# A change to a kernel

A Trainium2 kernel in raw Bass. Each change is traced through the code before it is run; then its result is given, and at the end why.

## The inputs

From the reference program:

~~~python
D_MODEL = 1024
BATCH = 1
SEQ = 256
DEPTH = 1
DEC_BATCH = 8
DEC_SEQ = 4
PAST_LEN = 2048
PAGE_SIZE = 128
D_MIX = D_MODEL
W_RWKV = D_MIX // 2
N_R = 64
H_R = W_RWKV // N_R
LORA_W = D_MODEL // 16
LORA_A = D_MODEL // 16
LORA_G = D_MODEL // 8
R_PROJ = 3 * W_RWKV + LORA_W + LORA_A + LORA_G
GN_EPS = 64e-5
W_GDN = D_MIX - W_RWKV
D_G = 128
H_G = W_GDN // D_G
GDN_CONV_DIM = 3 * W_GDN
CONV_W = 4
G_PROJ = GDN_CONV_DIM + W_GDN + 2 * H_G
P_TOT = R_PROJ + G_PROJ
GDN_CHUNK = 64
N_MEM = 256
H_X = 4
D_X = D_MODEL // H_X
N_EXPERTS = 32
TOP_K = 4
D_FF = D_MODEL
SWIGLU_LIMIT = 7.0
SWIGLU_ALPHA = 1.702
MOE_BLOCK = 128
RMS_EPS = 1e-6
kernel_name = 'hymba_rwkv7_gdn_memx_moe_step'
F32 = jnp.float32
~~~

The reference program's inputs, by name, type and shape:

~~~text
x_prompt: float32 [1, 256, 1024]
x_sample: float32 [8, 4, 1024]
mem_prompt: float32 [1, 256, 1024]
state_rwkv: float32 [1, 8, 8, 64, 64]
state_rwkv_shift: float32 [1, 8, 1792]
state_gdn: float32 [1, 8, 4, 128, 128]
state_gdn_conv: float32 [1, 8, 3, 1536]
cache_mem_k: float32 [1, 8, 256, 4, 256]
cache_mem_v: float32 [1, 8, 256, 4, 256]
norm_mix: float32 [1, 1024]
w_in: float32 [1, 1024, 3848]
mu_shift: float32 [1, 1792]
w0: float32 [1, 512]
w2_decay: float32 [1, 64, 512]
a0: float32 [1, 512]
a2_iclr: float32 [1, 64, 512]
g2_gate: float32 [1, 128, 512]
k_k: float32 [1, 512]
k_a: float32 [1, 512]
r_k: float32 [1, 8, 64]
lnx_w: float32 [1, 512]
lnx_b: float32 [1, 512]
conv_w: float32 [1, 4, 1536]
a_log: float32 [1, 4]
dt_bias: float32 [1, 4]
gdn_norm_w: float32 [1, 128]
w_out: float32 [1, 1024, 1024]
norm_cross: float32 [1, 1024]
norm_mem: float32 [1, 1024]
wq_x: float32 [1, 1024, 1024]
wk_x: float32 [1, 1024, 1024]
wv_x: float32 [1, 1024, 1024]
wo_x: float32 [1, 1024, 1024]
norm_ffn: float32 [1, 1024]
router_w: float32 [1, 1024, 32]
router_b: float32 [1, 32]
w1_e: float32 [1, 32, 1024, 2048]
b1_e: float32 [1, 32, 2048]
w2_e: float32 [1, 32, 1024, 1024]
b2_e: float32 [1, 32, 1024]
final_norm: float32 [1024]
~~~

## The kernel

This version passes the check below. Parts that the changes do not touch are left out, as marked.

~~~python
from contextlib import ExitStack
import concourse.bass as bass
from concourse import mybir
F32 = mybir.dt.float32
I32 = mybir.dt.int32
ALU = mybir.AluOpType
ACT = mybir.ActivationFunctionType
AXX = mybir.AxisListType.X
P = 128
D = 1024
KC = D // P
TP, NB, TS = 256, 8, 4
NS = NB * TS
T = TP + NS
TILES = [(0, P), (P, P), (TP, NS)]
HR, NR = 8, 64
HG, DG = 4, 128
PAIRS = HR * NR // P
# ... lines 19 to 29 left out
NM = 256
HX, DX = 4, 256
NE, TOPK = 32, 4
# ... lines 33 to 40 left out
        self.sem, self.n = sem, 0
# ... lines 42 to 45 left out
    def step(self, eng, ins):
        self.inc(ins)
        eng.wait_ge(self.sem, self.n)
# ... lines 49 to 65 left out
        def sb(st, name, shape, dt=F32, side="left"):
            return st.enter_context(nc.sbuf_tensor(name, shape, dt, side=side))
        ps = outer.enter_context(nc.psum_tensor("ps", [P, 8, 512], F32))
        ident = sb(outer, "ident", [P, P])
        ones = sb(outer, "ones", [P, P])
        x = sb(outer, "x", [P, 3, D])
        g8 = sb(outer, "g8", [P, 4, KC])
        stat = sb(outer, "stat", [P, 3, 4])
# ... lines 74 to 78 left out
                turned = sem("turned")
# ... lines 80 to 125 left out
        self.nc, self.a, self.outer, self.sb = nc, a, outer, sb
    def start(self):
        sem = semaphores(self.nc, self.outer, "ah")
# ... lines 129 to 141 left out
    st = ExitStack()
# ... lines 143 to 146 left out
        m.kvb, m.stat = kvb, stat
# ... lines 148 to 159 left out
    m.stri = sb(st, "stri", [P, P])
# ... lines 161 to 169 left out
    m.gate = sb(st, "gate", [P, PAIRS, T])
# ... lines 171 to 193 left out
        sem = semaphores(nc, states, "st")
# ... lines 195 to 210 left out
        self.kind, self.i, self.group, self.at, self.n = kind, i, group, at, n
# ... lines 212 to 215 left out
        at = 0
# ... lines 217 to 230 left out
        sem = semaphores(nc, st, "in")
        lvl, tri, tr64, tr4, stri, head64, blk4, bm4 = m.lvl, m.tri, m.tr64, m.tr4, m.stri, m.head64, m.blk4, m.bm4
        vec, sc, xm = m.vec, m.sc, m.xm
        hT = m.yT
# ... lines 235 to 238 left out
        row, shr, cvr = rc[0:1 + NB, 0:R_PROJ], rc[0:NB, 0:R_PROJ], rc[0:NB * NJ, R_PROJ:]
        memx = rc[:, 0:2 * D].rearrange("p (i d) -> p i d", i=2)
        junk = m.hTm[:, :, :].rearrange("p c n -> p (c n)").rearrange("p (i n) -> p i n", i=2)
        stat = m.stat
# ... lines 243 to 321 left out
        pairs = range(PAIRS)
# ... lines 323 to 326 left out
        turned, turned_ok = sem("turned"), sem("turned_ok")
# ... lines 328 to 332 left out
        rows_t, moved, stored = sem("rows_t"), sem("moved"), sem("stored")
        bt, x_ok, ex, ln, gs, gc, gm_ok, egc = (sem(n) for n in ("bt", "x", "ex", "ln", "gs", "gc", "gm", "egc"))
# ... lines 335 to 908 left out
def over(ap, n, at=1):
    v = ap.unsqueeze(at)
    shape = list(v.shape)
    shape[at] = n
    return v.broadcast_to(shape)
def invert(nc, sb, ps, ident, m, name, flats, groups):
    with ExitStack() as st:
        sem = semaphores(nc, st, name)
# ... lines 917 to 937 left out
        bank = {q: i % 8 for i, q in enumerate(order)}
# ... lines 939 to 1004 left out
        self.nc, self.ident, self.ps, self.hTm, self.kT, self.vtm = nc, ident, ps, hTm, kT, vtm
# ... lines 1006 to 1008 left out
        self.summed, self.kept = sem("kv_sum"), sem("kv_kept")
        self.stored = [sem(f"kv_out{j}") for j in range(2)]
# ... lines 1011 to 1053 left out
def sample_step(nc, a, out, sb, ps, ident, ones, m):
    with ExitStack() as st:
        sem = semaphores(nc, st, "sa")
# ... lines 1057 to 1086 left out
        turned, kept, picked = sem("turned"), [sem("kept_v"), sem("kept_a")], sem("picked")
        r_ok, r0_ok, zg_ok, vm_ok, small, ug_ok, un_ok, ym, um_ok, ugm_ok = (
            sem(n) for n in ("r", "r0", "zg", "vm", "small", "ug", "un", "ym", "um", "ugm"))
        upd, upd_ok, gst, faded, gst_ok, back, back_ok = (
            sem(n) for n in ("upd", "upd_ok", "gst", "faded", "gst_ok", "back", "back_ok"))
        dch = Count(sem("dve"))
        with nc.Block() as block:
# ... lines 1094 to 1129 left out
            def _(pe):
# ... lines 1131 to 1185 left out
                for j in range(2):
                    for e in range(NB):
                        for h in range(HG):
                            at = 256 * e + NS * (HG * j + h)
# ... lines 1190 to 1331 left out
            def _(act):
                act.wait_ge(dd, 1)
                nc.scalar.activation(dt[:, :], dt[:, :], ACT.Exp).then_inc(de, 1)
# ... lines 1335 to 1356 left out
def prompt_chunks(nc, out, sb, ps, ident, ones, m):
    with ExitStack() as st:
        sem = semaphores(nc, st, "pc")
# ... lines 1360 to 1373 left out
        with ExitStack() as s1:
# ... lines 1375 to 1386 left out
            with nc.Block() as block:
# ... lines 1388 to 1438 left out
                def _(dve):
                    for q in by_dve:
# ... lines 1441 to 1460 left out
                        else:
                            u = PAIRS * q[1]
                            dst = mb if q[0] == "mb" else mk
                            nc.vector.tensor_tensor(dst[:, u:u + PAIRS], b.rearrange("p (u j t) -> p u j t", u=PAIRS, j=2),
                                                    over(m.tr64h[:, :, :], PAIRS), ALU.mult).then_inc(v_done, 1)
                @block.scalar
                def _(act):
                    def turn(q):
# ... lines 1469 to 1477 left out
                        if q[0] in ("bt", "at"):
                            dst = be_tm if q[0] == "bt" else ka_tm
# ... lines 1480 to 1484 left out
                    for i in range(2):
                        nc.scalar.activation(dt[:, 4 * i:4 * i + 4], dt[:, 4 * i:4 * i + 4], ACT.Exp).then_inc(de, 1)
# ... lines 1487 to 1622 left out
        turned, kept, stored = (sem(n) for n in ("turned2", "kept", "stored"))
        with nc.Block() as block:
# ... lines 1625 to 1636 left out
            def _(sp):
                sp.dma_start(out[4][0, 0].rearrange("h k v -> k h v"), ss[:, :, :]).then_inc(stored, 16)
                sp.wait_ge(kept, 1)
                sp.dma_start(out[2][0, 0].rearrange("(q h) v k -> (h v) q k", h=2), rr[:, :, :]).then_inc(stored, 16)
                sp.wait_ge(stored, 32)
# ... lines 1642 to 1645 left out
def read_out(nc, sb, ps, ident, eps, m, ahead):
    with ExitStack() as st:
        sem = semaphores(nc, st, "ro")
# ... lines 1649 to 1652 left out
        zeroed, v_ok, root, spread, turned, kept = (sem(n) for n in ("zeroed", "var", "root", "spread", "turned", "kept"))
# ... lines 1654 to 1657 left out
        with nc.Block() as block:
# ... lines 1659 to 1669 left out
            def _(act):
                act.wait_ge(v_ok, 1)
                nc.scalar.activation(mom[:, 2, :], mom[:, 1, :], ACT.Sqrt, bias=eps[:, 1:2], scale=1.0 / NR).then_inc(
# ... lines 1673 to 1679 left out
            def _(dve):
# ... lines 1681 to 1691 left out
                nc.vector.tensor_tensor(y[:, 0:16, :], y[:, 0:16, :], over(mom[:, 2, 0:16], NR, 2), ALU.mult).then_inc(
# ... lines 1693 to 1700 left out
                nc.vector.tensor_tensor(g[:, :, :], g[:, :, :], over(mom[:, 3, 0:9], DG, 2), ALU.mult).then_inc(gok, 1)
# ... lines 1702 to 1751 left out
def project_add(nc, sb, ps, ident, x, yT, wt, w_in, name, load):
    with ExitStack() as st:
        sem = semaphores(nc, st, name)
        summed, part_ok = sem("summed"), sem("part_ok")
        part = sb(st, f"{name}_p", [P, DX])
        tiles = [(i, half) for half in range(2) for i in range(2)]
        with nc.Block() as block:
# ... lines 1759 to 1762 left out
            def _(pe):
                def prompt(k):
                    i, half = tiles[k]
                    pe.wait_ge(w_in[half], 16)
# ... lines 1767 to 1770 left out
                    ins.then_inc(summed, 1)
                for k in range(3):
                    prompt(k)
                for c in range(KC):
                    for j in range(4):
                        ins = nc.tensor.matmul(ps[NS * j:NS * j + NS, 4, 0:DX], yT[:, c, TP:T],
                                               wt[:, c, DX * j:DX * j + DX], start=(c == 0), stop=(c == KC - 1),
                                               tile_position=(0, NS * j))
                ins.then_inc(summed, 1)
# ... lines 1780 to 1784 left out
                ins.then_inc(summed, 1)
            @block.scalar
            def _(act):
                act.wait_ge(summed, 4)
                nc.scalar.copy(part[:, :], ps[:, 4, 0:DX]).then_inc(part_ok, 1)
            @block.vector
            def _(dve):
                for k, (i, half) in enumerate(tiles):
                    dve.wait_ge(summed, k + 1 + (k == 3))
                    v = x[:, i, 512 * half:512 * half + 512]
                    nc.vector.tensor_tensor(v, v, ps[:, k, :], ALU.add)
                dve.wait_ge(summed, 6)
                v = x[:NS, 2, :].rearrange("p (h d) -> p h d", h=2)
                nc.vector.tensor_tensor(v, v, ps[:NS, 5:7, :], ALU.add)
def attention(nc, a, out, ahead, sb, ps, ident, ones, x, g8, stat, eps, norm_stage, kT, vtm):
    with ExitStack() as st:
        sem = semaphores(nc, st, "at")
        h_tm = sb(st, "ah_tm", [P, 3, D])
        hT = sb(st, "ahT", [P, KC, T])
# ... lines 1804 to 1812 left out
        with ExitStack() as s1:
            sem = semaphores(nc, s1, "q")
            summed = sem("q_sum")
            with nc.Block() as block:
# ... lines 1817 to 1823 left out
                def _(pe):
                    pe.wait_ge(ahead.wq_in, 16)
                    for n in range(KC):
# ... lines 1827 to 1829 left out
                        ins.then_inc(summed, 1)
                @block.scalar
                def _(act):
                    for n in range(KC):
                        act.wait_ge(summed, n + 1)
# ... lines 1835 to 1838 left out
def prompt_attention(nc, sb, ps, ident, qT, kT, v, oT):
    with ExitStack() as st:
        sem = semaphores(nc, st, "pa")
# ... lines 1842 to 1844 left out
        s_done, mx_ok, e_ok, n_ok, turned, t_ok, o_done, d = (
            sem(n) for n in ("scores", "max", "exp", "norm", "turned", "t_ok", "o_done", "chain"))
        ch = Count(d)
        with nc.Block() as block:
# ... lines 1849 to 1873 left out
            def _(dve):
# ... lines 1875 to 1878 left out
                for h in range(HX):
                    dve.wait_ge(e_ok, 2 * h + 2)
                    ch.step(dve, nc.vector.reciprocal(mx[:, 2, 2 * h:2 * h + 2], mx[:, 1, 2 * h:2 * h + 2]))
                    nc.vector.tensor_tensor(pr[:, 2 * h:2 * h + 2, :], pr[:, 2 * h:2 * h + 2, :],
                                            over(mx[:, 2, 2 * h:2 * h + 2], NM, 2), ALU.mult).then_inc(n_ok, 1)
# ... lines 1884 to 1887 left out
            def _(act):
                for u in range(8):
                    act.wait_ge(mx_ok, u // 2 + 1)
                    nc.scalar.activation(pr[:, u, :], ps[:, u // 2, NM * (u % 2):NM * (u % 2) + NM], ACT.Exp,
                                         bias=mx[:, 0, u:u + 1], accum_out=mx[:, 1, u:u + 1]).then_inc(e_ok, 1)
# ... lines 1893 to 1898 left out
        sem = semaphores(nc, st, "ca")
# ... lines 1900 to 1915 left out
def sample_attention(nc, sb, ps, ident, qT, oT, cache):
    with ExitStack() as st:
        sem = semaphores(nc, st, "sx")
# ... lines 1919 to 1925 left out
        zeroed, q_ok, turned, kt_v, kt_a, s_done, mx_ok, e_ok, p_ok, pt_done, pm_ok, o_done, o_ok, ot_done = (
            sem(n) for n in ("zeroed", "q_ok", "turned", "kt_v", "kt_a", "s_done", "mx_ok", "e_ok", "p_ok", "pt_done",
                             "pm_ok", "o_done", "o_ok", "ot_done"))
        ch = Count(sem("chain"))
        with nc.Block() as block:
# ... lines 1931 to 1947 left out
            def _(pe):
                def scores(b):
                    pe.wait_ge(kt_v, 2 * b + 2)
                    pe.wait_ge(kt_a, 2 * b + 2)
                    for dc in range(2):
                        for h in range(HX):
                            n, r = 2 * h + dc, slice(NS * h, NS * h + NS)
                            ins = nc.tensor.matmul(ps[r, 0, 0:NM], qm[:, n, b, :], kbT[:, b % 2, n, :],
                                                   start=(b == 0 and dc == 0), stop=(b == NB - 1 and dc == 1),
                                                   tile_position=(0, NS * h))
# ... lines 1958 to 1979 left out
                for b in range(NB):
                    pe.wait_ge(v_in[b % NV], 16 * (b // NV + 1))
                    for mt in range(2):
                        for h in range(HX):
                            r = slice(NS * h, NS * h + NS)
                            ins = nc.tensor.matmul(ps[r, 2, 0:DX], pm[:, mt, b, r], cache.v[b % NV][:, mt, DX * h:DX * h + DX],
                                                   start=(b == 0 and mt == 0), stop=(b == NB - 1 and mt == 1),
                                                   tile_position=(0, NS * h))
# ... lines 1988 to 2023 left out
            def _(act):
# ... lines 2025 to 2027 left out
                nc.scalar.activation(pr[:, :], ps[:, 0, 0:NM], ACT.Exp, bias=mx[:, 0:1], accum_out=mx[:, 1:2]).then_inc(
                    e_ok, 1)
                act.wait_ge(o_done, NB)
                nc.scalar.copy(os_[:, :], ps[:, 2, 0:DX]).then_inc(o_ok, 1)
CAP = 64
# ... lines 2033 to 2041 left out
def experts(nc, a, out, ahead, sb, ps, ident, ones, x, g8, stat, eps, norm_stage):
    with ExitStack() as st:
        sem = semaphores(nc, st, "mo")
# ... lines 2045 to 2051 left out
        code = sb(st, "code", [P, 3, NE])
        gate = sb(st, "gate_e", [P, 3, NE])
        tab = sb(st, "tab", [1, LIST + 2], I32)
# ... lines 2055 to 2061 stand in the diff
            for h in range(2):
                sp.dma_start(w2[:, h].unsqueeze(1), w2_d[h][:, 0:1]).then_inc(w2_in[h], 16)
# ... lines 2064 to 2071 stand in the diff
        off = sb(st, "off", [P, 2, 3])
        xe = sb(st, "xe", [P, 512])
        xeT = sb(st, "xeT", [P, 2, HK, CAP])
# ... lines 2075 to 2078 left out
        b1_in = [sem(f"b1_in{s}") for s in range(2)]
        w1_half, w2_half = sem("w1_half"), sem("w2_half")
        w1_done, cmb_done, gath_done, xt_done, gt_done, at_done, w2_done = (
            sem(n) for n in ("w1_done", "cmb_done", "gath_done", "xt_done", "gt_done", "at_done", "w2_done"))
# ... lines 2083 to 2092 stand in the diff
        with nc.Block() as block:
# ... lines 2094 to 2100 stand in the diff
                    e = expert(k)
                    for h in range(2):
                        sp.wait_ge((w2_half, w2_done)[h], k)
                        sp.dma_start(w2[:, h].unsqueeze(1), w2_d[h][:, e]).then_inc(w2_in[h], 16)
                more = sp.value_load(tab[0:1, LIST:LIST + 1], min_val=NE // 2 - 1, max_val=LIST // 2 - 2)
                for s in range(2):
                    load_b1(slice(s, s + 1), s)
                with sp.Fori(0, more) as i:
                    for s in range(2):
                        k = 2 * i + s
                        e = expert(k + 2)
                        for h in range(2):
                            sp.wait_ge((w1_half, w1_done)[h], k + 1)
                            sp.dma_start(w1[s][h].unsqueeze(1), w1_d[h][:, e]).then_inc(w1_in[s][h], 16)
                            if h == 0:
                                load_b1(e, s)
                        load_w2(k + 1)
# ... lines 2118 to 2128 stand in the diff
                nc.gpsimd.memset(y[:, :], 0.0).then_inc(y_ok, 1)
                nc.gpsimd.memset(gT[:, 0:2, :], 0.0).then_inc(gt_ok, 1)
                zero_dead(nc, st)
            @block.tensor
            def _(pe):
                def gather():
                    for i, (t0, n) in enumerate(TILES):
                        for half in range(2):
                            ins = nc.tensor.matmul(ps[CAP * half:CAP * half + CAP, 3, :], sel[:n, i, :],
                                                   h_tm[:n, i, 512 * half:512 * half + 512], start=(i == 0),
                                                   stop=(i == 2))
                    ins.then_inc(gath_done, 1)
                def turn_x():
                    for c in range(HK):
# ... lines 2143 to 2151 stand in the diff
                gather()
                pe.wait_ge(xe_ok, 1)
                turn_x()
                with pe.Fori(0, pairs) as j:
                    for s in range(2):
# ... lines 2157 to 2167 stand in the diff
                                for g in range(2):
                                    for half in range(2):
                                        c0 = D * g + 512 * half
                                        ins = nc.tensor.matmul(ps[CAP * half:CAP * half + CAP, g, :], xeT[:, h, c, :],
# ... lines 2172 to 2177 left out
                        pe.wait_ge(gt_ok, k + 1)
# ... lines 2179 to 2181 left out
                        pe.wait_ge(add_ok, 3 * k + 2)
# ... lines 2183 to 2186 left out
                        for c in range(HK):
                            ins = nc.tensor.transpose(ps[:, 5, P * c:P * c + P], hl[:, c::HK], ident[:])
# ... lines 2189 to 2197 stand in the diff
                        for h in range(2):
                            pe.wait_ge(w2_in[h], 16 * k + 16)
                            for c in range(HK):
                                for half in range(2):
                                    ins = nc.tensor.matmul(ps[CAP * half:CAP * half + CAP, 2, :], actT[:, c, h, :],
                                                           w2[:, h, c, 512 * half:512 * half + 512],
                                                           start=(h == 0 and c == 0), stop=(h == 1 and c == HK - 1))
                            if h == 0:
                                ins.then_inc(w2_half, 1)
                        ins.then_inc(w2_done, 1)
# ... lines 2208 to 2215 stand in the diff
                    nc.scalar.copy(xe[:, :], ps[:, 3, :]).then_inc(xe_ok, 1)
                pairs = count_of(act)
                act.wait_ge(gath_done, 1)
                take_x()
                with act.Fori(0, pairs) as j:
                    for s in range(2):
# ... lines 2222 to 2226 left out
                        act.wait_ge(at_done, k + 1)
                        nc.scalar.copy(th[:, :], ps[:, 5, :]).then_inc(at_ok, 1)
# ... lines 2229 to 2248 stand in the diff
                                            over(gfx[:, :, :].rearrange("p h c -> p c h"), CAP, 3),
                                            ALU.mult).then_inc(xT_ok, 1)
                def offset(w, e, k, steps):
                    nc.vector.tensor_scalar(off[:, w, :], code[:, :, e].rearrange("p i o -> p (i o)"), base[:, k], None,
# ... lines 2253 to 2265 stand in the diff
                offset(0, slice(0, 1), slice(0, 1), 1)
                select(0)
                weigh(slice(0, 1))
                dve.wait_ge(gath_done, 1)
                offset(1, slice(1, 2), slice(1, 2), 2)
# ... lines 2271 to 2273 left out
                with dve.Fori(0, pairs) as j:
                    for s in range(2):
# ... lines 2276 to 2279 left out
                        dve.wait_ge(cmb_done, 3 * k + 1)
# ... lines 2281 to 2287 left out
                        dve.wait_ge(cmb_done, 3 * k + 2)
                        add(1, 6)
                        dve.wait_ge(xt_done, k + 2)
                        turned_x()
# ... lines 2292 to 2316 stand in the diff
        rw = sb(st, "rw", [P, KC, NE])
        rb = sb(st, "rb", [P, NE])
        b2 = sb(st, "b2", [NE, D])
        lg = sb(st, "lg", [P, 3, NE])
        mask = sb(st, "mask", [P, 3, NE])
        onei = sb(st, "onei", [P, NE])
        top = sb(st, "top", [P, 3, 8])
        idx = sb(st, "idx", [P, 3, 8], mybir.dt.uint32)
# ... lines 2325 to 2336 stand in the diff
            def _(sp):
                sp.dma_start(rw[:, :, :], a["router_w"][0].rearrange("(p c) e -> p c e", c=KC)).then_inc(loaded, 16)
                sp.dma_start(rb[:, :], a["router_b"][0].partition_broadcast(P)).then_inc(loaded, 16)
                sp.dma_start(b2[:, :], a["b2_e"][0]).then_inc(loaded, 16)
# ... lines 2341 to 2344 left out
            def _(pool):
                def step(ins):
                    pool_c.step(pool, ins)
# ... lines 2348 to 2371 stand in the diff
                                           start=(j == 0), stop=(j == 2))
                for j, (t0, n) in enumerate(TILES):
                    ins = nc.tensor.transpose(ps[:NE, 7, t0:t0 + n], gate[:n, j, :], ident[:n, :n])
                ins.then_inc(turned, 1)
                pe.wait_ge(made, 2)
                nc.tensor.matmul(ps[:, 0, 0:1], stri[:], q[:, Q_OVER:Q_OVER + 1], start=True, stop=True)
                nc.tensor.matmul(ps[:, 0, 1:2], ones[:], q[:, Q_OVER:Q_OVER + 1], start=True, stop=True).then_inc(
                    turned, 1)
# ... lines 2380 to 2439 stand in the diff
                dve.wait_ge(turned, 2)
# ... lines 2441 to 2450 left out
                d.step(dve, nc.vector.tensor_scalar(q[:, 7:8], q[:, Q_POS + 1:Q_POS + 2], 0.5, NE / 2 + 0.25, ALU.mult,
                                                    ALU.add))
                nc.vector.tensor_copy(tab[0:1, LIST + 1:LIST + 2], q[0:1, 7:8])
                nc.vector.tensor_scalar(tab[0:1, LIST:LIST + 1], q[0:1, 7:8], 1.0, None, ALU.subtract)
                dve.wait_ge(turned, 3)
# ... lines 2456 to 2465 stand in the diff
        'norm_cross', 'norm_mem', 'wq_x', 'wk_x', 'wv_x', 'wo_x',
        'norm_ffn', 'router_w', 'router_b', 'w1_e', 'b1_e', 'w2_e', 'b2_e', 'final_norm']
_OUTS = [(1, TP, D), (NB, TS, D),
         (1, 1, HR, NR, NR), (1, 1, R_PROJ), (1, 1, HG, DG, DG), (1, 1, CW - 1, CONV),
         (1, 1, NM, HX, DX), (1, 1, NM, HX, DX),
# ... lines 2471 to 2477 left out
    arrays, ins, outs = {}, {}, []
# ... lines 2479 to 2481 left out
        ins[name] = nc.dram_tensor(f"in_{name}_dram", arr.shape, _mybir.dt.from_np(arr.dtype),
                                   kind="ExternalInput").ap()
# ... lines 2484 to 2488 left out
~~~

## The check

Each version is built for the chip and then run in the instruction-level simulator with its race detector on. The run must end, and the outputs must be finite and agree with the reference within bounds. A version can fail by a data race, a semaphore race, a deadlock, NaN or inf, wrong values, a read of memory that it has not written, or a refusal by the build. The simulator fills memory that was never written with NaN and refuses most reads of bytes that still belong to an earlier tile.

## Change 1, to the kernel above

~~~diff
--- before.py
+++ after.py
@@ -2055,7 +2055,8 @@
         base = sb(st, "base", [P, LIST])
         iota = sb(st, "iota", [P, CAP])
         gfx = sb(st, "gfx", [P, 2, HK])
-        pick = sb(st, "pick", [4, 4, CAP])
+        pick = sb(st, "pick", [P, 2, CAP])
+        xs = x[:, 2, 0:DX]
         w1_d, w2_d = w1_view(a), a["w2_e"][0].rearrange("e (h p c) n -> h p e c n", h=2, c=HK)
         def load_first(sp):
             load_w1(sp, a, ahead, 0)
@@ -2064,8 +2065,8 @@
             for h in range(2):
                 sp.dma_start(w1[1][h].unsqueeze(1), w1_d[h][:, 1:2]).then_inc(w1_in[1][h], 16)
         route(nc, a, st, sb, ps, ident, ones, x, g8, stat, eps, norm_stage, h_tm, code, gate, tab, base, iota, gfx,
-              pick, load_first)
-        b1 = sb(st, "b1", [4, 2, 512])
+              pick, xs, load_first)
+        b1 = sb(st, "b1", [CAP + 2, 2, 512])
         sel = sb(st, "sel", [P, 3, CAP])
         gsel = sb(st, "gsel", [P, 3, 2, CAP])
         gT = sb(st, "gT", [P, 3, P])
@@ -2083,10 +2084,13 @@
         th_ok, xe_ok, at_ok, y_ok = (sem(n) for n in ("th_ok", "xe_ok", "at_ok", "y_ok"))
         hg_ok, act_ok, add_ok, sel_ok, xT_ok, g_ok, gt_ok, chain = (
             sem(n) for n in ("hg_ok", "act_ok", "add_ok", "sel_ok", "xT_ok", "g_ok", "gt_ok", "chain"))
-        b1_d = a["b1_e"][0].rearrange("e (r n) -> r e n", n=512)
+        b1_d = a["b1_e"][0].rearrange("e (g r n) -> g r e n", g=2, n=512)
         fy, gf = h_tm, w1[1][1][:, 0, 0:D]
         gf_in, normed, stored, squared, rooted = (sem(n) for n in ("gf_in", "normed", "stored", "squared", "rooted"))
-        inverted = sem("inverted")
+        inverted, xs_ok, added, back = (sem(n) for n in ("inverted", "xs_ok", "added", "back"))
+        xb = ps[:NS, 2:4, :].rearrange("p h d -> p (h d)")
+        whole = {0: x[:, 0, :], 1: x[:, 1, :], 2: xb}
+        ends = (0, 2, 1)
         last_bank = (6, 4, 0)
         def count_of(eng):
             return eng.value_load(tab[0:1, LIST + 1:LIST + 2], min_val=NE // 2, max_val=LIST // 2 - 1)
@@ -2094,7 +2098,8 @@
             @block.sync
             def _(sp):
                 def load_b1(e, s):
-                    sp.dma_start(b1[:, s].unsqueeze(1), b1_d[:, e]).then_inc(b1_in[s], 16)
+                    for g in range(2):
+                        sp.dma_start(b1[CAP * g:CAP * g + 2, s].unsqueeze(1), b1_d[g][:, e]).then_inc(b1_in[s], 16)
                 def expert(k):
                     return bass.ds(sp.value_load(tab[0:1, bass.ds(k, 1)], min_val=0, max_val=NE - 1), 1)
                 def load_w2(k):
@@ -2118,11 +2123,11 @@
                 load_w2(2 * more + 1)
                 sp.wait_ge(w1_done, 2 * more + 2)
                 sp.dma_start(gf, a["final_norm"].partition_broadcast(P)).then_inc(gf_in, 16)
-                for i in range(2):
-                    sp.wait_ge(normed, i + 1)
-                    sp.dma_start(out[0][0].rearrange("(i p) d -> i p d", p=P)[i], fy[:, i, :]).then_inc(stored, 16)
-                sp.wait_ge(normed, 3)
-                sp.dma_start(out[1].rearrange("b t d -> (b t) d"), fy[:NS, 2, :]).then_inc(stored, 16)
+                for at, i in enumerate(ends):
+                    sp.wait_ge(normed, at + 1)
+                    dst = (out[1].rearrange("b t d -> (b t) d") if i == 2 else
+                           out[0][0].rearrange("(i p) d -> i p d", p=P)[i])
+                    sp.dma_start(dst, fy[:TILES[i][1], i, :]).then_inc(stored, 16)
                 sp.wait_ge(stored, 48)
             @block.gpsimd
             def _(pool):
@@ -2143,9 +2148,16 @@
                         ins = nc.tensor.transpose(ps[:, 4, P * c:P * c + P], xe[:, c::HK], ident[:])
                     ins.then_inc(xt_done, 1)
                 def combine(i, b):
-                    for half in range(2):
-                        r = slice(CAP * half, CAP * half + CAP)
-                        ins = nc.tensor.matmul(ps[:, b + half, :], gT[r, i, :], y[r, :], start=True, stop=True)
+                    if i == 2:
+                        for j in (0, 2, 1, 3):
+                            r = slice(CAP * (j // 2), CAP * (j // 2) + CAP)
+                            ins = nc.tensor.matmul(ps[NS * j:NS * j + NS, b, 0:DX], gT[r, 2, NS * j:NS * j + NS],
+                                                   y[r, DX * (j % 2):DX * (j % 2) + DX], start=True, stop=True,
+                                                   tile_position=(CAP * (j // 2), NS * j))
+                    else:
+                        for half in range(2):
+                            r = slice(CAP * half, CAP * half + CAP)
+                            ins = nc.tensor.matmul(ps[:, b + half, :], gT[r, i, :], y[r, :], start=True, stop=True)
                     ins.then_inc(cmb_done, 1)
                 pairs = count_of(pe)
                 pe.wait_ge(sel_ok, 1)
@@ -2157,11 +2169,12 @@
                         k = 2 * j + s
                         pe.wait_ge(xT_ok, k + 1)
                         pe.wait_ge(add_ok, 3 * k + 1)
-                        pe.wait_ge(b1_in[s], 16 * j + 16)
-                        for half in range(2):
-                            for g in range(2):
-                                ins = nc.tensor.matmul(ps[CAP * half:CAP * half + CAP, g, :], pick[:, 2 * g + half, :],
-                                                       b1[:, s, :], start=True, stop=False)
+                        pe.wait_ge(b1_in[s], 32 * j + 32)
+                        for g in range(2):
+                            r = slice(CAP * g, CAP * g + 2)
+                            for half in range(2):
+                                ins = nc.tensor.matmul(ps[CAP * half:CAP * half + CAP, g, :], pick[r, half, :],
+                                                       b1[r, s, :], start=True, stop=False)
                         for h in range(2):
                             pe.wait_ge(w1_in[s][h], 16 * j + 16)
                             for c in range(HK):
@@ -2189,9 +2202,9 @@
                         ins.then_inc(at_done, 1)
                         combine(2, 0)
                         pe.wait_ge(g_ok, k + 1)
-                        for i, (t0, n) in enumerate(TILES):
-                            ins = nc.tensor.transpose(ps[:, 3, t0:t0 + n], gsel[:n, i].rearrange("p r t -> p (r t)"),
-                                                      ident[:n, :n])
+                        for i in range(3):
+                            ins = nc.tensor.transpose(ps[:, 3, P * i:P * i + P], gsel[:, i].rearrange("p r t -> p (r t)"),
+                                                      ident[:])
                         ins.then_inc(gt_done, 1)
                         pe.wait_ge(at_ok, k + 1)
                         actT = th[:, :].rearrange("p (c h t) -> p c h t", c=HK, h=2)
@@ -2208,8 +2221,13 @@
                 pe.wait_ge(y_ok, 2 * pairs + 1)
                 pe.wait_ge(gt_ok, 2 * pairs + 1)
                 pe.wait_ge(add_ok, 6 * pairs + 1)
-                for i in range(3):
+                for i in (0, 2, 1):
                     combine(i, last_bank[i])
+                pe.wait_ge(xs_ok, 1)
+                for j in range(4):
+                    ins = nc.tensor.matmul(ps[:NS, 2 + j // 2, DX * (j % 2):DX * (j % 2) + DX],
+                                           ident[:, NS * j:NS * j + NS], xs, start=True, stop=True)
+                ins.then_inc(back, 1)
             @block.scalar
             def _(act):
                 def take_x():
@@ -2229,20 +2247,24 @@
                         act.wait_ge(w2_done, k + 1)
                         nc.scalar.activation(y[:, :], ps[:, 2, :], ACT.Copy, scale=0.5).then_inc(y_ok, 1)
                 nc.scalar.activation(stat[:, 0, 3:4], eps[:, 0:1], ACT.Sqrt)
-                for i, (_, n) in enumerate(TILES):
-                    act.wait_ge(add_ok, 6 * pairs + i + 2)
-                    nc.scalar.activation(fy[:n, i, :], x[:n, i, :], ACT.Square, accum_out=stat[:n, i, 0:1]).then_inc(
+                for at, i in enumerate(ends):
+                    n = TILES[i][1]
+                    if i == 2:
+                        act.wait_ge(back, 1)
+                    else:
+                        act.wait_ge(added, i + 1)
+                    nc.scalar.activation(fy[:n, i, :], whole[i], ACT.Square, accum_out=stat[:n, i, 0:1]).then_inc(
                         squared, 1)
-                    act.wait_ge(squared, i + 1)
+                    act.wait_ge(squared, at + 1)
                     nc.scalar.activation(stat[:n, i, 1:2], stat[:n, i, 0:1], ACT.Sqrt, bias=eps[:n, 0:1],
                                          scale=1.0 / D).then_inc(rooted, 1)
             @block.vector
             def _(dve):
                 ch = Count(chain)
-                def add(i, b):
-                    n = TILES[i][1]
-                    v = x[:n, i, :].rearrange("p (h d) -> p h d", h=2)
-                    nc.vector.tensor_tensor(v, v, ps[:n, b:b + 2, :], ALU.add).then_inc(add_ok, 1)
+                def add(i, b, done=None):
+                    v, w = ((xs, ps[:, b, 0:DX]) if i == 2 else
+                            (x[:, i, :].rearrange("p (h d) -> p h d", h=2), ps[:, b:b + 2, :]))
+                    nc.vector.tensor_tensor(v, v, w, ALU.add).then_inc(add_ok if done is None else done, 1)
                 def turned_x():
                     nc.vector.tensor_tensor(xeT[:, :, :, :].rearrange("p h c t -> p c h t"),
                                             ps[:, 4, :].rearrange("p (c h t) -> p c h t", c=HK, h=2),
@@ -2253,13 +2275,13 @@
                                             ALU.subtract).then_inc(chain, 1)
                     dve.wait_ge(chain, steps)
                 def select(w=1):
-                    for i, (_, n) in enumerate(TILES):
-                        ins = nc.vector.tensor_scalar(sel[:n, i, :], iota[:n, :], off[:n, w, i:i + 1], None, ALU.is_equal)
+                    for i in range(3):
+                        ins = nc.vector.tensor_scalar(sel[:, i, :], iota[:, :], off[:, w, i:i + 1], None, ALU.is_equal)
                     ins.then_inc(sel_ok, 1)
                 def weigh(e):
-                    for i, (_, n) in enumerate(TILES):
-                        ins = nc.vector.tensor_scalar(gsel[:n, i], over(iota[:n, :], 2), off[:n, 0, i:i + 1],
-                                                      gate[:n, i, e], ALU.is_equal, ALU.mult)
+                    for i in range(3):
+                        ins = nc.vector.tensor_scalar(gsel[:, i], over(iota[:, :], 2), off[:, 0, i:i + 1],
+                                                      gate[:, i, e], ALU.is_equal, ALU.mult)
                     ins.then_inc(g_ok, 1)
                 pairs = count_of(dve)
                 nc.vector.memset(gT[:, 2, :], 0.0).then_inc(add_ok, 1)
@@ -2292,25 +2314,26 @@
                         dve.wait_ge(cmb_done, 3 * k + 3)
                         add(2, 0)
                         dve.wait_ge(gt_done, k + 1)
-                        nc.vector.tensor_copy(gT[:, :, :].rearrange("p i t -> p (i t)")[:, 0:T], ps[:, 3, 0:T]).then_inc(gt_ok, 1)
+                        nc.vector.tensor_copy(gT[:, :, :].rearrange("p i t -> p (i t)"), ps[:, 3, 0:3 * P]).then_inc(gt_ok, 1)
                         e1 = bass.ds(dve.value_load(tab[0:1, bass.ds(k + 1, 1)], min_val=0, max_val=NE - 1), 1)
                         offset(0, e1, bass.ds(k + 1, 1), 3 * k + 4)
                         weigh(e1)
                         e2 = bass.ds(dve.value_load(tab[0:1, bass.ds(k + 2, 1)], min_val=0, max_val=NE - 1), 1)
                         offset(1, e2, bass.ds(k + 2, 1), 3 * k + 5)
                         select()
-                for i in range(3):
-                    dve.wait_ge(cmb_done, 6 * pairs + i + 1)
-                    add(i, last_bank[i])
+                for at, i in enumerate(ends):
+                    dve.wait_ge(cmb_done, 6 * pairs + at + 1)
+                    add(i, last_bank[i], xs_ok if i == 2 else added)
                 dve.wait_ge(gf_in, 16)
-                for i, (_, n) in enumerate(TILES):
-                    dve.wait_ge(rooted, i + 1)
+                for at, i in enumerate(ends):
+                    n = TILES[i][1]
+                    dve.wait_ge(rooted, at + 1)
                     nc.vector.reciprocal(stat[:n, i, 2:3], stat[:n, i, 1:2]).then_inc(inverted, 1)
-                    dve.wait_ge(inverted, i + 1)
-                    nc.vector.scalar_tensor_tensor(fy[:n, i, :], x[:n, i, :], stat[:n, i, 2:3], gf[:n, :], ALU.mult,
+                    dve.wait_ge(inverted, at + 1)
+                    nc.vector.scalar_tensor_tensor(fy[:n, i, :], whole[i], stat[:n, i, 2:3], gf[:n, :], ALU.mult,
                                                    ALU.mult).then_inc(normed, 1)
 def route(nc, a, outer, sb, ps, ident, ones, x, g8, stat, eps, norm_stage, h_tm, code, gate, tab, base, iota, gfx,
-          pick, load_first):
+          pick, xs, load_first):
     with ExitStack() as st:
         sem = semaphores(nc, st, "rt")
         hT = sb(st, "ehT", [P, KC, T])
@@ -2325,12 +2348,14 @@
         idf = sb(st, "idf", [P, 3, 8])
         sm = sb(st, "sm", [P, 3, 2])
         stri = sb(st, "estri", [P, P])
+        stri4 = sb(st, "estri4", [NS, 4, NS])
         gateT = sb(st, "gateT", [NE, T])
-        mrep = sb(st, "mrep", [P, 3, 4, NE])
+        mrep = hT[:, :, :].rearrange("p c t -> p (c t)")[:, 0:12 * NE].rearrange("p (i j e) -> p i j e", i=3, j=4)
         q = sb(st, "q", [P, 8])
         hit = sb(st, "hit", [P, 3, NE])
         Q_E, Q_OFF, Q_OVER, Q_POS = range(4)
         loaded, made, summed, moved, ex, turned = (sem(n) for n in ("in", "made", "sum", "moved", "exp", "turned"))
+        quarter = [slice(NS * j, NS * j + NS) for j in range(4)]
         pool_c, d = Count(sem("pool")), Count(sem("dve"))
         with nc.Block() as block:
             @block.sync
@@ -2348,24 +2373,29 @@
                 step(nc.gpsimd.iota(iota[:, :], [[1, CAP]], 0, 0, allow_small_or_imprecise_dtypes=True))
                 step(nc.gpsimd.memset(stri[:, :], 1.0))
                 step(nc.gpsimd.affine_select(stri[:], stri[:], [[1, P]], ALU.is_ge, 0.0, -1, -1))
-                step(nc.gpsimd.memset(pick[:, :, :], 1.0))
-                step(nc.gpsimd.affine_select(pick[:, :, :], pick[:, :, :], [[-1, 4], [0, CAP]], ALU.is_equal, 0.0, 0, 1))
+                step(nc.gpsimd.memset(stri4[:, :, :], 1.0))
+                step(nc.gpsimd.affine_select(stri4[:, :, :], stri4[:, :, :], [[0, 4], [1, NS]], ALU.is_ge, 0.0, -1, -1))
                 step(nc.gpsimd.iota(hit[:, 0, 0:4], [[-NE, 4]], 0, 1, allow_small_or_imprecise_dtypes=True))
         norm_stage("ffn", x, TILES, 3, hT, h_tm)
         with nc.Block() as block:
             @block.tensor
             def _(pe):
-                for i, (t0, n) in enumerate(TILES):
+                for i, (t0, n) in enumerate(TILES[:2]):
                     for c in range(KC):
                         ins = nc.tensor.matmul(ps[:n, i, 0:NE], hT[:, c, t0:t0 + n], rw[:, c, :], start=(c == 0),
                                                stop=(c == KC - 1))
                     ins.then_inc(summed, 1)
+                for c in range(KC):
+                    for j, r in enumerate(quarter):
+                        ins = nc.tensor.matmul(ps[r, 2, 0:NE], hT[:, c, TP:T], rw[:, c, :], start=(c == 0),
+                                               stop=(c == KC - 1), tile_position=(0, NS * j))
+                ins.then_inc(summed, 1)
                 pe.wait_ge(made, 1)
-                for i, (t0, n) in enumerate(TILES):
-                    for j in range(i + 1):
-                        m = TILES[j][1]
-                        lhs = ones[:m, :n] if j < i else stri[:n, :n]
-                        ins = nc.tensor.matmul(ps[:n, 3 + i, 0:NE], lhs, mask[:m, j, :], start=(j == 0), stop=(j == i))
+                for i in range(3):
+                    for j in range(i):
+                        nc.tensor.matmul(ps[:, 3 + i, 0:NE], ones[:, :], mask[:, j, :], start=(j == 0), stop=False)
+                    lhs, m = (stri4[:, :, :].rearrange("p j t -> p (j t)"), NS) if i == 2 else (stri[:, :], P)
+                    ins = nc.tensor.matmul(ps[:, 3 + i, 0:NE], lhs, mask[:m, i, :], start=(i == 0), stop=True)
                 for j in range(3):
                     m = TILES[j][1]
                     ins = nc.tensor.matmul(ps[:, 6, 0:1], mrep[:m, j].rearrange("p b e -> p (b e)"), ones[:m, 0:1],
@@ -2380,60 +2410,68 @@
                 pe.wait_ge(made, 3)
                 nc.tensor.matmul(ps[:, 1, 0:2 * NE], ones[:], hit[:, 1:3, :].rearrange("p j m -> p (j m)"), start=True,
                                  stop=True).then_inc(turned, 1)
-                for i, (t0, n) in enumerate(TILES):
+                for i, (t0, n) in enumerate(TILES[:2]):
                     for half in range(2):
                         ins = nc.tensor.matmul(ps[:n, 2 + 2 * i + half, :], gateT[:, t0:t0 + n],
                                                b2[:, 512 * half:512 * half + 512], start=True, stop=True)
                     ins.then_inc(turned, 1)
+                for j, r in enumerate(quarter):
+                    nc.tensor.matmul(ps[r, 6, 0:DX], ident[:NS, :NS], x[:NS, 2, DX * j:DX * j + DX], start=True,
+                                     stop=False, tile_position=(0, NS * j))
+                for j, r in enumerate(quarter):
+                    ins = nc.tensor.matmul(ps[r, 6, 0:DX], gateT[:, TP:T], b2[:, DX * j:DX * j + DX], start=False,
+                                           stop=True, tile_position=(0, NS * j))
+                ins.then_inc(turned, 1)
             @block.scalar
             def _(act):
-                for i, (_, n) in enumerate(TILES):
+                for i in range(3):
                     act.wait_ge(moved, i + 1)
-                    nc.scalar.activation(top[:n, i, 4:8], top[:n, i, 0:4], ACT.Exp, bias=sm[:n, i, 0:1],
-                                         accum_out=sm[:n, i, 1:2]).then_inc(ex, 1)
+                    nc.scalar.activation(top[:, i, 4:8], top[:, i, 0:4], ACT.Exp, bias=sm[:, i, 0:1],
+                                         accum_out=sm[:, i, 1:2]).then_inc(ex, 1)
             @block.vector
             def _(dve):
+                for half in range(2):
+                    r = slice(CAP * half, CAP * half + CAP)
+                    nc.vector.tensor_copy(pick[r, :, :], over(ident[r, CAP * half:CAP * half + 2], CAP, 2))
                 d.step(dve, nc.vector.tensor_scalar(hit[:, 1, 0:4], hit[:, 0, 0:4], 0.0, None, ALU.is_ge))
                 d.step(dve, nc.vector.tensor_reduce(q[:, Q_OFF:Q_OFF + 1], hit[:, 1, 0:4], AXX, ALU.add))
                 d.step(dve, nc.vector.scalar_tensor_tensor(q[:, Q_E:Q_E + 1], q[:, Q_OFF:Q_OFF + 1], -float(NE),
                                                            hit[:, 0, 0:1], ALU.mult, ALU.add))
                 d.step(dve, nc.vector.tensor_scalar(q[:, Q_E:Q_E + 1], q[:, Q_E:Q_E + 1], float(NE), None, ALU.add))
                 nc.vector.tensor_scalar(q[:, Q_OFF:Q_OFF + 1], q[:, Q_OFF:Q_OFF + 1], float(CAP), None, ALU.mult)
-                for i, (_, n) in enumerate(TILES):
+                for i in range(3):
                     dve.wait_ge(summed, i + 1)
-                    d.step(dve, nc.vector.tensor_tensor(lg[:n, i, :], ps[:n, i, 0:NE], rb[:n, :], ALU.add))
-                    d.step(dve, nc.vector.max(top[:n, i, :], lg[:n, i, :]))
-                    d.step(dve, nc.vector.max_index(idx[:n, i, :], top[:n, i, :], lg[:n, i, :]))
-                    nc.vector.tensor_copy(idf[:n, i, :], idx[:n, i, :])
-                    nc.vector.tensor_scalar(sm[:n, i, 0:1], top[:n, i, 0:1], -1.0, None, ALU.mult).then_inc(moved, 1)
+                    d.step(dve, nc.vector.tensor_tensor(lg[:, i, :], ps[:, i, 0:NE], rb[:, :], ALU.add))
+                    d.step(dve, nc.vector.max(top[:, i, :], lg[:, i, :]))
+                    d.step(dve, nc.vector.max_index(idx[:, i, :], top[:, i, :], lg[:, i, :]))
+                    nc.vector.tensor_copy(idf[:, i, :], idx[:, i, :])
+                    nc.vector.tensor_scalar(sm[:, i, 0:1], top[:, i, 0:1], -1.0, None, ALU.mult).then_inc(moved, 1)
                 dve.wait_ge(moved, 3)
-                for i, (_, n) in enumerate(TILES):
+                for i in range(3):
                     dve.wait_ge(ex, i + 1)
-                    d.step(dve, nc.vector.reciprocal(sm[:n, i, 1:2], sm[:n, i, 1:2]))
-                    d.step(dve, nc.vector.tensor_scalar(top[:n, i, 4:8], top[:n, i, 4:8], sm[:n, i, 1:2], None,
+                    d.step(dve, nc.vector.reciprocal(sm[:, i, 1:2], sm[:, i, 1:2]))
+                    d.step(dve, nc.vector.tensor_scalar(top[:, i, 4:8], top[:, i, 4:8], sm[:, i, 1:2], None,
                                                         ALU.mult))
                     for j in range(TOPK):
-                        one = mask[:n, i, :] if j == 0 else onei[:n, :]
-                        d.step(dve, nc.vector.tensor_scalar(one, iota[:n, 0:NE], idf[:n, i, j:j + 1], None,
+                        one = mask[:, i, :] if j == 0 else onei[:, :]
+                        d.step(dve, nc.vector.tensor_scalar(one, iota[:, 0:NE], idf[:, i, j:j + 1], None,
                                                             ALU.is_equal))
-                        g = top[:n, i, 4 + j:5 + j]
+                        g = top[:, i, 4 + j:5 + j]
                         if j == 0:
-                            ins = nc.vector.tensor_scalar(gate[:n, i, :], one, g, None, ALU.mult)
+                            ins = nc.vector.tensor_scalar(gate[:, i, :], one, g, None, ALU.mult)
                         else:
-                            nc.vector.tensor_tensor(mask[:n, i, :], mask[:n, i, :], one, ALU.add)
-                            ins = nc.vector.scalar_tensor_tensor(gate[:n, i, :], one, g, gate[:n, i, :], ALU.mult,
+                            nc.vector.tensor_tensor(mask[:, i, :], mask[:, i, :], one, ALU.add)
+                            ins = nc.vector.scalar_tensor_tensor(gate[:, i, :], one, g, gate[:, i, :], ALU.mult,
                                                                  ALU.add)
                         d.step(dve, ins)
-                    ins = nc.vector.tensor_copy(mrep[:n, i], over(mask[:n, i, :], 4))
+                    ins = nc.vector.tensor_copy(mrep[:, i], over(mask[:, i, :], 4))
                 ins.then_inc(made, 1)
                 dve.wait_ge(turned, 1)
-                d.step(dve, nc.vector.memset(code[:, :, :], -1.0))
-                for i, (_, n) in enumerate(TILES):
-                    ins = nc.vector.scalar_tensor_tensor(code[:n, i, :], ps[:n, 3 + i, 0:NE], 1.0, mask[:n, i, :],
+                for i in range(3):
+                    ins = nc.vector.scalar_tensor_tensor(code[:, i, :], ps[:, 3 + i, 0:NE], 1.0, mask[:, i, :],
                                                          ALU.add, ALU.mult)
                 d.step(dve, ins)
-                for i, (_, n) in enumerate(TILES):
-                    nc.vector.tensor_scalar(code[:n, i, :], code[:n, i, :], 1.0, None, ALU.subtract)
+                nc.vector.tensor_scalar(code[:, :, :], code[:, :, :], 1.0, None, ALU.subtract)
                 nc.vector.tensor_copy(gateT[:, :], ps[:NE, 7, 0:T])
                 nc.vector.tensor_tensor(q[:, Q_OVER:Q_OVER + 1], ps[:, 6, 0:1], q[:, Q_OFF:Q_OFF + 1],
                                         ALU.is_gt).then_inc(made, 1)
@@ -2456,10 +2494,12 @@
                 nc.vector.tensor_copy(tab[0:1, 0:NE], iota[0:1, 0:NE])
                 nc.vector.tensor_copy(tab[0:1, NE:LIST], ps[0:1, 1, 0:NE])
                 nc.vector.tensor_scalar(base[:, NE:LIST], ps[:, 1, NE:2 * NE], 5.0 * CAP, None, ALU.add)
-                for i, (_, n) in enumerate(TILES):
+                for i in range(2):
                     dve.wait_ge(turned, 4 + i)
-                    v = x[:n, i, :].rearrange("p (h d) -> p h d", h=2)
-                    nc.vector.tensor_tensor(v, v, ps[:n, 2 + 2 * i:4 + 2 * i, :], ALU.add)
+                    v = x[:, i, :].rearrange("p (h d) -> p h d", h=2)
+                    nc.vector.tensor_tensor(v, v, ps[:, 2 + 2 * i:4 + 2 * i, :], ALU.add)
+                dve.wait_ge(turned, 6)
+                nc.vector.tensor_copy(xs, ps[:, 6, 0:DX])
 _INS = ['x_prompt', 'x_sample', 'mem_prompt', 'state_rwkv', 'state_rwkv_shift', 'state_gdn', 'state_gdn_conv',
         'cache_mem_k', 'cache_mem_v', 'norm_mix', 'w_in', 'mu_shift', 'w0', 'w2_decay', 'a0', 'a2_iclr', 'g2_gate',
         'k_k', 'k_a', 'r_k', 'lnx_w', 'lnx_b', 'conv_w', 'a_log', 'dt_bias', 'gdn_norm_w', 'w_out',
~~~

### Trace

1. Diff in order.
 - experts setup: `pick` [P,2,CAP], `xs = x[:, 2, 0:DX]`, `b1` [66,2,512], `b1_d` split by g, semaphores `xs_ok`, `added`, `back`, view `xb` on banks 2-3 and `ends = (0, 2, 1)`.
 - SP: two DMAs per `load_b1`; output stores follow `ends`.
 - PE: `combine(2, b)` as four tiled matmuls in one bank; bias matmuls on row tiles 0 and 64; gate transposes at full width; final order 0,2,1, then `back`.
 - ACT and DVE tails use `whole`, `added`, `back`; `add`, `select`, `weigh` and the `gT` copy are widened.
 - route: `stri4`, `mrep` on top of `hT`, sample tokens repeated in four quarters, `pick` from `ident`, bank 6 rebuild of x into `xs`.

2. Bias load: does the increment still match? `load_b1` adds 2 x 16 per call, and PE waits `32 * j + 32`. At j=0 this needs both halves of the first load, at j=1 both loads. The refill for k+2 is issued after `w1_half` reaches k+1, posted after the h=0 matmuls of k, which follow the bias wait. So no increment from the next load can fill the count early, and b1 has been read. Shapes: `b1_d[g][:, e]` is [2,1,512], matching `b1[CAP*g:CAP*g+2, s].unsqueeze(1)`.

3. Bias values: `pick[64h+p, a, t] = ident[64h+p, 64h+a]`, hence 1 where p equals a. With r = 64g..64g+1, lhsT `pick[r, half, :]` is [2,64] and selects b1 row `half` of group g. The old row was 2g+half, and "(g r n)" gives the same. Row tile 0 writes only bank 0 and row tile 64 only bank 1; the following w1 matmuls start False on the same columns. Rows 2..65 between the used b1 rows are never read.

4. Router logits: quarter j writes `ps[32j:32j+32, 2, 0:NE]` from the 32 columns of `hT`, start at c==0. Does one start clear another quarter? The Trainium skill's PSUM page confines a first_mm clear to the bank times the quadrants written, so no. All 128 rows of bank 2 exist before `summed` 3, and `lg`, `top`, `idx`, `sm`, `mask`, `gate` then have all rows written.

5. `mrep` over `hT`: 12*32 = 384 of 2304 elements per partition. First write comes after DVE passed `summed` 3 (every hT matmul done) and `moved` 3. No hT reader follows in the printed lines. The count matmul takes `mrep[:m, j]` with m=32 for j=2, so samples count once.

6. Prefix sums: i=0 uses `stri` with start True; i=1 ones then stri; i=2 ones twice and `stri4` [32,128] against `mask[:32]`. `stri4` keeps t-1-p >= 0, strict as `stri`, in each quarter. Pool fills it in the first block, PE reads it in a later one. `code` is written on all rows, so the dropped memset of -1 leaves no hole: an unselected entry becomes 0*(..)-1 = -1.

7. Rebuilding x: PE copies `x[:NS, 2, 256j..]` into quarter j of bank 6 with start True, then adds gateT times b2 with start False. Bits are set on those columns of each quadrant, so it adds. Bank 6's earlier reader, the Q_OVER compare, is covered by `made` 2. Counts of `turned`: 1,2,3 then 4,5 for the prompt tiles, 6 for the quarters; DVE waits 6 before writing `xs`. PE's x reads are done by then, so the overlap of `xs` with x row block 2 is safe, and rows 32..127 get their first write here.

8. `combine(2, b)`: j uses r = 64*(j//2), y columns 256*(j%2), so quarter j holds output columns 256j..256j+255. gT columns 32j.. hold the same tokens, because `gsel` rows are replicated and the transposes are now full 128. First trip: gT[:,2] memset by DVE, y and gT[:,0:2] by Pool. Question: row tiles 0 and 64 run together in one bank. The tensor tiling guide quoted in the skill's PSUM page warns about different row tiles in one bank, but the measured collision is per bank and quadrant, and here quadrants are 0,2,1,3, all distinct. K=64, M=32, positions (0,0),(64,64),(0,32),(64,96) agree with operand and output starts. A stricter checker would object; that remains a residual risk.

9. Loop counts: cmb_done still 3 per k, add_ok 1+3 per k. Bank 0 of trip k+1 waits add_ok 3(k+1)+1, the third add of k. The `gT` copy reads 384 columns of bank 3, all written by three transposes.

10. Tail: PE combines 0 (banks 6-7), 2 (bank 0), 1 (banks 4-5); DVE adds in the same order at 6*pairs+1, +2, +3. `xs_ok` rises at the second, `added` at the first and third. PE then waits `xs_ok` and writes banks 2 and 3: bank 2's ACT reader is covered by `y_ok` 2*pairs+1, bank 3's DVE reader by `gt_ok` 2*pairs+1. Each matmul picks quarter j through `ident[:, 32j:32j+32]`; a second start in a bank clears bits, not data.

11. ACT: at=0 waits added 1; at=1 waits back 1; at=2 waits added 2. squared and rooted rise by at+1. DVE reads `xb` only after rooted 2, when ACT's Square of it is over, so the two never share banks 2-3. One PSUM tensor input in the DVE op is legal. SP stores index at 0,1,2 with fy 0,2,1; total 48. No wait cycle: PE's `back` needs only DVE's second add.

12. Space: pick shrinks 1024 to 512 bytes, stri4 adds 512, the 1536-byte mrep allocation goes, b1 stays 4096. No growth.

13. Nothing printed fails. Riskiest access is the four-quadrant `combine(2, b)` in one bank from two row tiles, closed by the distinct output slices `NS * j:NS * j + NS`; next the `xb` reuse of banks 2-3, closed by the `y_ok`, `gt_ok` and `back` waits. The forecast is a pass.

Verdict before the run: it passes the check (chance of passing: 79 in 100).

### Result

The version passed the check. It also gave the right result on a Trainium2 chip.

## Why change 1 passed

A near version failed with a data race:

~~~text
PsumBankConflict: PSUM bank conflict (core 0): PE WRITE(ps) and the earlier PE WRITE(ps) both use PSUM bank 2, partitions 0-31, and nothing orders them: the earlier instruction is PE instruction #5111 and engine PE is only synchronized with PE instructions through #5108. PSUM collision: two Tensor Engine matmuls from different row tiles (stationary operands at SBUF partitions 0 and 32, tiling mode 32x32) write the same PSUM bank quadrant (partitions 0-31 and 0-31) without ordering. The PE array runs different row tiles of one tiling mode concurrently; on trn2 this is NRT error 1004 (PSUM_COLLISION) at 4 or more fp32 columns per matmul and silently wrong sums at 1-2 columns.
[cut]
~~~

From that version to this one:

~~~diff
--- before.py
+++ after.py
@@ -2226,7 +2226,6 @@
                 pe.wait_ge(xs_ok, 1)
                 for j in range(4):
-                    r = slice(NS * j, NS * j + NS)
-                    ins = nc.tensor.matmul(ps[:NS, 2 + j // 2, DX * (j % 2):DX * (j % 2) + DX], ident[r, r], xs[r],
-                                           start=True, stop=True, tile_position=(NS * j, 0))
+                    ins = nc.tensor.matmul(ps[:NS, 2 + j // 2, DX * (j % 2):DX * (j % 2) + DX],
+                                           ident[:, NS * j:NS * j + NS], xs, start=True, stop=True)
                 ins.then_inc(back, 1)
             @block.scalar
~~~

The delicate place is the copy-back that returns the four quarters of `xs` to `ps[:NS, 2:4, :]`. All four outputs start at partition 0, and j=0 and j=1 share bank 2, as j=2 and j=3 share bank 3.

The line `ident[:, NS * j:NS * j + NS], xs, start=True, stop=True` keeps it right. Each matmul contracts all 128 partitions, so none occupies its own 32-row tile, and the identity columns select the quarter. The other 96 rows meet zeros and must be finite. `nc.vector.tensor_copy(xs, ps[:, 6, 0:DX])` writes every row from a bank 6 that the four quarter matmuls fill.

The near version used `ident[r, r], xs[r]` with `tile_position=(NS * j, 0)`: row tiles 0 and 32 into partitions 0-31 of bank 2, and row tiles 64 and 96 into the same partitions of bank 3. Its message gives bank 2, partitions 0-31, row tiles 0 and 32, so #5111 is likely the j=0 matmul and the other j=1.

The deciding rule, in the message and on the PSUM skill page, is that different row tiles of one tiling mode may not write one bank quadrant unordered. `combine(2, b)` also uses two row tiles in one bank, but its outputs `ps[NS * j:NS * j + NS, b, 0:DX]` lie in four quadrants. AWS's guide, quoted on that page, words its ban per bank; the page's measured collision is per bank and quadrant.

The trace in hindsight. The forecast was right. Step 8 decided it best, by testing row tiles against quadrants in `combine(2, b)`; its doubt about "a stricter checker" is settled, since checker and chip run both passed. Step 10 reached the copy-back but weighed only start bits and bank readers, never whether its four writers to partitions 0-31 were different row tiles, which was the near version's fault.

Step 3 is false in "Rows 2..65 between the used b1 rows are never read": rows 64 and 65 are read for g=1, and the unread rows are 2..63.

Step 2's posting of `w1_half` and step 7's "first write" of x rows 32..127 rested on left-out lines.

To carry over. When small matmuls of one tiling mode are placed on different row tiles, compare the output bank and 32-partition quadrant of each pair; outputs in one quadrant need one shared row tile, such as a full 128-row contraction whose unused rows are written and finite, or an ordering.
